# A change to a kernel

A Trainium2 kernel in Tile for eight cores. Each change is traced through the code before it is run; then its result is given, and at the end why.

## The inputs

From the reference program:

~~~python
D_MODEL = 1024
BATCH = 1
SEQ = 4096
DEPTH = 1
POOL_WIDTH = D_MODEL
POOL_WINDOWS = (2, 4, 8, 16)
N_POOL_GROUPS = len(POOL_WINDOWS)
POOL_GROUP_DIM = POOL_WIDTH // N_POOL_GROUPS
MLSTM_WIDTH = D_MODEL
N_HEADS = 4
HEAD_DIM = MLSTM_WIDTH // N_HEADS
QKV_BLOCK = 4
N_QKV_BLOCKS = MLSTM_WIDTH // QKV_BLOCK
CONV_K = 4
CHUNK = 128
MIX_WIDTH = POOL_WIDTH + MLSTM_WIDTH
IN_WIDTH = 2 * POOL_WIDTH + 3 * MLSTM_WIDTH
EPS = 1e-6
kernel_name = "hybrid_pool_mlstm_parallel_heads"
_first_inputs = setup_float32
_narrow_inputs = setup_float32
~~~

The reference program's inputs, by name, type and shape, before any split over the cores:

~~~text
x: bfloat16 [1, 4096, 1024]
norm_w: bfloat16 [1, 1024]
w_in: bfloat16 [1, 1024, 5120]
pool_w: bfloat16 [1, 4, 256, 256]
pool_scale: bfloat16 [1, 1024]
conv_w: bfloat16 [1, 4, 1024]
conv_b: bfloat16 [1, 1024]
w_q: bfloat16 [1, 256, 4, 4]
w_k: bfloat16 [1, 256, 4, 4]
w_v: bfloat16 [1, 256, 4, 4]
w_if: bfloat16 [1, 3072, 8]
b_if: bfloat16 [1, 8]
mh_norm_w: bfloat16 [1, 1024]
m_skip: bfloat16 [1, 1024]
w_out: bfloat16 [1, 2048, 1024]
final_norm_w: bfloat16 [1024]
~~~

## The kernel

This version passes the check below.

~~~python
import math
from contextlib import ExitStack
import concourse.bass as bass
import concourse.tile as tile
from concourse import mybir
from concourse.libnrt import PhysicalAddress, get_dma_mask_from_physical, logical_to_physical_core_id
ACT = mybir.ActivationFunctionType
ALU = mybir.AluOpType
BF = mybir.dt.bfloat16
F32 = mybir.dt.float32
ET = mybir.EngineType
D = 1024
ROWS = 512
HALO = 16
NT = 4
NH = 4
KT = 8
WINS = (2, 4, 8, 16)
EPS = 1e-6
GROUPS = [list(range(8))]
LN16 = math.log(16.0)
PK = 262
SIG, SIL, LNE = "sigmoid_and_others", "silu_and_others", "natural_log_exp_and_others"
def input_shard_spec():
    return {"x": (None, ("core_a", "core_b", "hbm"), None)}
def kernel(tc: tile.TileContext, ins: dict, outs: list) -> None:
    nc = tc.nc
    with ExitStack() as es:
        es.enter_context(
            tc.manual_schedule(engines={ET.PE, ET.Activation, ET.DVE, ET.Pool, ET.SP})
        )
        body(tc, nc, ins, outs, es)
def body(tc, nc, ins, outs, es):
    out = outs[0]
    x = ins["x"][0]
    w_in = ins["w_in"][0].rearrange("(k p) n -> p k n", p=128)
    w_out = ins["w_out"][0].rearrange("(k p) n -> p k n", p=128)
    V, S, T, G = nc.vector, nc.scalar, nc.tensor, nc.gpsimd
    cst = es.enter_context(tc.tile_pool(name="cst", bufs=1))
    per = es.enter_context(tc.tile_pool(name="per", bufs=1))
    rot = es.enter_context(tc.tile_pool(name="rot", bufs=2))
    pps = es.enter_context(tc.tile_pool(name="pps", bufs=8, space=bass.MemoryType.PSUM))
    def ps(shape, dt=F32):
        return pps.tile(shape, dt, tag="ps", name="ps")
    S.preload_act_table_set(SIG)
    xs_t = []
    def wblk(src):
        t = rot.tile([128, KT, 512], BF, tag="w", bufs=5, name="wb")
        h = KT // 2
        nc.sync.dma_start(out=t[:, 0:h, :], in_=src[:, 0:h, :])
        nc.sync.dma_start(out=t[:, h:KT, :], in_=src[:, h:KT, :])
        return t
    wb = {}
    def win(nm, i):
        c = {"px": 0, "pz": 1, "mx": 2, "mz": 3, "mo": 4}[nm] * D + i * 512
        wb[nm, i] = wblk(w_in[:, :, c : c + 512])
    def ldx(t):
        xt = per.tile([128, D], BF, name=f"x{t}")
        nc.sync.dma_start(out=xt[:], in_=x[t * 128 : (t + 1) * 128, :])
        xs_t.append(xt)
    nwT = cst.tile([128, KT], BF, name="nwT")
    vecs = cst.tile([64, 128], BF, name="vecs")
    ldx(0)
    ldx(1)
    w_mo0 = rot.tile([128, KT, 512], BF, tag="w", bufs=5, name="wb")
    wb["mo", 0] = w_mo0
    nc.sync.dma_start(out=w_mo0[:, 0:4, :], in_=w_in[:, 0:4, 4 * D : 4 * D + 512])
    with nc.allow_non_contiguous_dma(reason="small"):
        nc.sync.dma_start(out=nwT[:], in_=ins["norm_w"][0].rearrange("(k p) -> p k", p=128))
    ldx(2)
    nc.sync.dma_start(out=w_mo0[:, 4:8, :], in_=w_in[:, 4:8, 4 * D : 4 * D + 512])
    ldx(3)
    for row, nm in ((0, "conv_w"), (32, "conv_b"), (40, "pool_scale"), (48, "mh_norm_w"), (56, "m_skip")):
        if nm == "conv_w":
            nc.sync.dma_start(out=vecs[0:32, :], in_=ins[nm][0].rearrange("j (k p) -> (j k) p", p=128))
        else:
            nc.sync.dma_start(out=vecs[row : row + 8, :], in_=ins[nm][0].rearrange("(k p) -> k p", p=128))
    wsm = {}
    for nm in ("w_q", "w_k", "w_v"):
        t = cst.tile([128, KT, 4], BF, name=nm + "_s")
        nc.sync.dma_start(out=t[:], in_=ins[nm][0].rearrange("(k n) c d -> (n c) k d", n=32))
        wsm[nm] = t
    win("mo", 1)
    wif = cst.tile([128, 24, 8], BF, name="wif")
    nc.sync.dma_start(out=wif[:], in_=ins["w_if"][0].rearrange("(k p) g -> p k g", p=128))
    bi = cst.tile([36, 1], BF, name="bi")
    bsrc = ins["b_if"][0].rearrange("(g h) -> g h", h=4)
    nc.sync.dma_start(out=bi[0:4, :], in_=bsrc[0].unsqueeze(1))
    nc.sync.dma_start(out=bi[32:36, :], in_=bsrc[1].unsqueeze(1))
    win("mx", 0)
    win("mx", 1)
    win("pz", 0)
    pw = cst.tile([128, 4, 2, 256], BF, tag="pw", name="pw")
    nc.sync.dma_start(out=pw[:], in_=ins["pool_w"][0].rearrange("g (k p) d -> p g k d", p=128))
    zw = rot.tile([128, 512], BF, tag="xs", bufs=3, name="zw")
    V.memset(zw[:], 0.0)
    for _ in range(3):
        zp = ps([128, 512])
        for j in range(4):
            T.matmul(zp[:], lhsT=zw[:, 0:128], rhs=zw[:], start=(j == 0), stop=(j == 3))
    msk = cst.tile([128, 8], F32, name="msk")
    V.memset(msk[:], 1.0)
    V.memset(msk[:, 0:1], 0.0)
    pidv = V.partition_id()
    hm = cst.tile([128, 1], F32, name="hm")
    V.tensor_copy(out=hm[:], in_=msk[:, bass.ds(pidv, 1)])
    ihm = cst.tile([128, 1], F32, name="ihm")
    V.tensor_scalar(out=ihm[:], in0=hm[:], scalar1=-1.0, scalar2=1.0, op0=ALU.mult, op1=ALU.add)
    epsb = cst.tile([128, 1], F32, name="epsb")
    V.memset(epsb[:], EPS)
    ones4 = cst.tile([4, 128], F32, name="ones4")
    V.memset(ones4[:], 1.0)
    ident = cst.tile([128, 128], BF, name="ident")
    G.memset(ident[:], 0.0)
    eul = cst.tile([128, 1], F32, name="eul")
    G.memset(eul[:], math.e)
    mhalf = cst.tile([128, 1], F32, name="mhalf")
    G.memset(mhalf[:], -0.5)
    G.affine_select(
        out=ident[:], in_=ident[:], compare_op=ALU.not_equal, fill=1.0, base=0,
        pattern=[[-1, 128]], channel_multiplier=1,
    )
    ss = cst.tile([128, 5], F32, name="ss")
    rs = cst.tile([128, 5], F32, name="rs")
    bmask = cst.tile([128, 32], BF, name="bmask")
    def rms_stats(xt, n, c):
        jk = rot.tile([128, D], BF, tag="xs", bufs=3, name="jk")
        S.activation(out=jk[:n, :], in_=xt[:n, :], func=ACT.Square, accum_out=ss[:n, c : c + 1])
        G.tensor_scalar(
            out=rs[:n, c : c + 1], in0=ss[:n, c : c + 1], scalar1=1.0 / D, scalar2=EPS,
            op0=ALU.mult, op1=ALU.add,
        )
        G.tensor_tensor(out=rs[:n, c : c + 1], in0=rs[:n, c : c + 1], in1=mhalf[:n, :], op=ALU.pow)
    def rms_apply(xt, n, c):
        xn = rot.tile([128, D], BF, tag="xs", bufs=3, name="xn")
        V.tensor_scalar_mul(out=xn[:n, :], in0=xt[:n, :], scalar1=rs[:n, c : c + 1])
        return xn
    uT = per.tile([128, KT, HALO + ROWS], BF, tag="uT", name="uT")
    sg = per.tile([128, NT, D], BF, name="sg")
    def urow(t, k):
        return uT[:, k, HALO + t * 128 : HALO + (t + 1) * 128]
    def mo_proj(t, i):
        p = ps([128, 512])
        for k in range(KT):
            T.matmul(p[:], lhsT=urow(t, k), rhs=wb["mo", i][:, k, :], start=(k == 0), stop=(k == KT - 1))
        return p
    def mo_act(p, t, i):
        S.activation(out=sg[:, t, i * 512 : (i + 1) * 512], in_=p[:], func=ACT.Sigmoid)
    def trans_mm(xn, n):
        p = ps([128, KT, n], BF)
        for k in range(KT):
            T.transpose(p[:, k, :], xn[:n, k * 128 : (k + 1) * 128], ident[:n, :n])
        return p
    def trans_ev(p, n, c0):
        for h in range(2):
            V.tensor_mul(
                uT[:, h * 4 : h * 4 + 4, c0 : c0 + n], p[:, h * 4 : h * 4 + 4, :],
                nwT[:, h * 4 : h * 4 + 4].unsqueeze(2).to_broadcast([128, 4, n]),
            )
    rms_stats(xs_t[0], 128, 0)
    rms_stats(xs_t[1], 128, 1)
    xn = rms_apply(xs_t[0], 128, 0)
    tp0 = trans_mm(xn, 128)
    xn = rms_apply(xs_t[1], 128, 1)
    trans_ev(tp0, 128, HALO)
    tp1 = trans_mm(xn, 128)
    trans_ev(tp1, 128, HALO + 128)
    rms_stats(xs_t[2], 128, 2)
    p0 = mo_proj(0, 0)
    xn = rms_apply(xs_t[2], 128, 2)
    tp2 = trans_mm(xn, 128)
    trans_ev(tp2, 128, HALO + 256)
    rms_stats(xs_t[3], 128, 3)
    mo_act(p0, 0, 0)
    p1 = mo_proj(1, 0)
    xn = rms_apply(xs_t[3], 128, 3)
    tp3 = trans_mm(xn, 128)
    mo_act(p1, 1, 0)
    trans_ev(tp3, 128, HALO + 384)
    p2 = mo_proj(2, 0)
    mo_act(p2, 2, 0)
    p3 = mo_proj(3, 0)
    mo_act(p3, 3, 0)
    G.memset(bmask[:], 1.0)
    G.affine_select(
        out=bmask[:], in_=bmask[:], compare_op=ALU.is_ge, fill=0.0, base=0,
        pattern=[[-4, 32]], channel_multiplier=1,
    )
    G.affine_select(
        out=bmask[:], in_=bmask[:], compare_op=ALU.is_ge, fill=0.0, base=3,
        pattern=[[4, 32]], channel_multiplier=-1,
    )
    bd = {}
    for nm in ("w_q", "w_k", "w_v"):
        t = cst.tile([128, KT, 32, 4], BF, tag=nm + "_bd", name=nm + "_bd")
        G.tensor_tensor(
            out=t[:],
            in0=wsm[nm][:].unsqueeze(2).to_broadcast([128, KT, 32, 4]),
            in1=bmask[:].unsqueeze(1).unsqueeze(3).to_broadcast([128, KT, 32, 4]),
            op=ALU.mult,
        )
        bd[nm] = t[:].rearrange("p k n d -> p k (n d)")
    vT = cst.tile([128, 64], F32, name="vT")
    p = ps([128, 64], BF)
    T.transpose(p[:], vecs[:], ident[:64, :64])
    V.tensor_copy(out=vT[:], in_=p[:])
    convw = lambda j, k: vT[:, j * 8 + k : j * 8 + k + 1]
    convb = lambda k: vT[:, 32 + k : 33 + k]
    pscale = lambda k: vT[:, 40 + k : 41 + k]
    mhw = lambda k: vT[:, 48 + k : 49 + k]
    skipw = lambda k: vT[:, 56 + k : 57 + k]
    gx = cst.tile([128, KT, 36], BF, name="gx")
    gm = cst.tile([128, KT, 36], BF, name="gm")
    G.memset(gx[:], 0.0)
    G.memset(gm[:], 0.0)
    bdT = {}
    def fold_T(nm):
        p = ps([128, KT, 128], BF)
        for k in range(KT):
            T.transpose(p[:, k, :], bd[nm][:, k, :], ident[:])
        t = rot.tile([128, KT, 128], BF, tag="xs", bufs=3, name="bdT")
        S.copy(out=t[:], in_=p[:])
        bdT[nm] = t
    def fold_mm(dst, parts):
        p = ps([128, KT, 8])
        for k in range(KT):
            for j, (nm, o) in enumerate(parts):
                T.matmul(p[:, k, :], lhsT=bdT[nm][:, k, :], rhs=wif[:, o + k, :],
                         start=(j == 0), stop=(j == len(parts) - 1))
        V.tensor_copy(out=dst[:, :, 0:4], in_=p[:, :, 0:4])
        V.tensor_copy(out=dst[:, :, 32:36], in_=p[:, :, 4:8])
    mqk = cst.tile([128, KT, 128], BF, tag="w_q_bd", name="mqk")
    def fold_qk():
        for i in range(2):
            p = ps([128, 4, 128])
            for k in range(4):
                T.matmul(p[:, k, :], lhsT=bdT["w_q"][:, i * 4 + k, :], rhs=bdT["w_k"][:, i * 4 + k, :],
                         start=True, stop=True)
            V.tensor_copy(out=mqk[:, i * 4 : i * 4 + 4, :], in_=p[:])
    for t in range(NT):
        mo_act(mo_proj(t, 1), t, 1)
    S.preload_act_table_set(SIL)
    win("pz", 1)
    win("px", 0)
    Bd, Bo, Bh, Ch, Cl = {}, {}, {}, {}, {}
    corr = cst.tile([128, 4, HALO], F32, name="corr")
    G.memset(corr[:], 0.0)
    for g, w in enumerate(WINS):
        for t in range(w - 1):
            G.memset(corr[:, g, t : t + 1], float(w) / (t + 1) - 1.0)
    G.tensor_scalar(
        out=corr[:].rearrange("p g t -> p (g t)"), in0=corr[:].rearrange("p g t -> p (g t)"),
        scalar1=ihm[:, 0:1], scalar2=1.0, op0=ALU.mult, op1=ALU.mult,
    )
    for g, w in enumerate(WINS):
        b = cst.tile([128, 128], BF, name=f"Bd{g}")
        G.memset(b[:], 1.0 / w)
        G.affine_select(out=b[:], in_=b[:], compare_op=ALU.is_ge, fill=0.0, base=0,
                        pattern=[[1, 128]], channel_multiplier=-1)
        G.affine_select(out=b[:], in_=b[:], compare_op=ALU.is_ge, fill=0.0, base=w - 1,
                        pattern=[[-1, 128]], channel_multiplier=1)
        c32 = cst.tile([128, HALO], F32, tag="c32", bufs=2, name="c32")
        G.tensor_tensor(out=c32[:], in0=b[:, 0:HALO], in1=corr[:, g, :], op=ALU.mult)
        ch = cst.tile([128, HALO], BF, name=f"Ch{g}")
        G.tensor_copy(out=ch[:], in_=c32[:])
        cl_ = cst.tile([128, HALO], BF, name=f"Cl{g}")
        G.tensor_tensor(out=cl_[:], in0=c32[:], in1=ch[:], op=ALU.subtract)
        G.tensor_tensor(out=b[:], in0=b[:], in1=ident[:], op=ALU.subtract)
        bo = cst.tile([128, HALO], BF, name=f"Bo{g}")
        G.memset(bo[:], 1.0 / w)
        G.affine_select(out=bo[:], in_=bo[:], compare_op=ALU.is_ge, fill=0.0, base=w - 1 - 128,
                        pattern=[[-1, HALO]], channel_multiplier=1)
        bh = cst.tile([HALO, HALO], BF, name=f"Bh{g}")
        G.memset(bh[:], 1.0 / w)
        G.affine_select(out=bh[:], in_=bh[:], compare_op=ALU.is_ge, fill=0.0, base=w - 1 - HALO,
                        pattern=[[-1, HALO]], channel_multiplier=1)
        Bd[g], Bo[g], Bh[g], Ch[g], Cl[g] = b, bo, bh, ch, cl_
    identf = cst.tile([4, 4], F32, name="identf")
    G.tensor_copy(out=identf[:], in_=ident[0:4, 0:4])
    sel = cst.tile([4, 4, 128], BF, name="sel")
    G.tensor_copy(out=sel[:], in_=identf[:].unsqueeze(2).to_broadcast([4, 4, 128]))
    def proj_T(wt, mcol):
        p = ps([128, ROWS])
        for k in range(KT):
            T.matmul(p[:], lhsT=wt[:, k, mcol * 128 : (mcol + 1) * 128], rhs=uT[:, k, HALO:],
                     start=(k == 0), stop=(k == KT - 1))
        return p
    mxs = per.tile([128, KT * (HALO + ROWS)], BF, tag="mxs", name="mxs")
    mxT = mxs[:].rearrange("p (k s) -> p k s", k=KT)
    xcT = per.tile([128, KT, ROWS], BF, tag="xcT", name="xcT")
    yp = per.tile([128, KT, ROWS], BF, name="yp")
    def conv(m):
        acc = rot.tile([128, ROWS], F32, tag="f2", bufs=4, name="acc")
        V.tensor_scalar(out=acc[:], in0=mxT[:, m, HALO:], scalar1=convw(3, m), scalar2=convb(m),
                        op0=ALU.mult, op1=ALU.add)
        for j in (2, 1, 0):
            V.scalar_tensor_tensor(
                out=acc[:], in0=mxT[:, m, HALO - 3 + j : HALO - 3 + j + ROWS],
                scalar=convw(j, m), in1=acc[:], op0=ALU.mult, op1=ALU.add,
            )
        return acc
    def gather8(dst, src):
        with tc.collective(replica_groups=GROUPS, shared_outs=[dst[:]], sems=1) as cc:
            inc = cc.remote_dma_broadcast_einops(
                dst[:], src[:], remote_sem=cc.sems[0], repeat="R p f -> S p R f"
            )
            cc.wait_inc(cc.sems[0], inc, acquire=[dst[:]])
    mxe = per.tile([128, 8, KT * 4], BF, name="mxe")
    mxh = per.tile([128, KT * 4], BF, name="mxh")
    pxs = per.tile([128, KT * HALO], BF, name="pxs")
    before = (pidv + 7) % 8
    G.memset(mxT[:, :, 0:HALO], 0.0)
    prev = None
    for i in range(2):
        for mm in range(4):
            m = i * 4 + mm
            p = proj_T(wb["mx", i], mm)
            S.copy(out=mxT[:, m, HALO:], in_=p[:])
            if prev is not None:
                S.activation(out=xcT[:, m - 1, :], in_=prev[:], func=ACT.Silu)
            prev = conv(m)
            if m == 3:
                fold_T("w_q")
                fold_T("w_k")
            if m == 4:
                fold_T("w_v")
            if m == 6:
                fold_mm(gx, (("w_q", 0), ("w_k", 8)))
            if m == 7:
                fold_mm(gm, (("w_v", 16),))
                fold_qk()
    win("px", 1)
    win("mz", 0)
    G.tensor_copy(out=mxh[:].rearrange("p (k s) -> p k s", k=KT), in_=mxT[:, :, HALO + ROWS - 4 :])
    gather8(mxe, mxh)
    def conv_head():
        V.tensor_scalar_mul(
            out=mxT[:, :, HALO - 4 : HALO],
            in0=mxe[:, bass.ds(before, 1), :].rearrange("p o (k s) -> p (o k) s", k=KT), scalar1=hm[:, 0:1],
        )
        hd = cst.tile([128, 2, KT, 3], F32, name="hd")
        cw = lambda j: vT[:, j * 8 : j * 8 + 8].unsqueeze(2).to_broadcast([128, KT, 3])
        for j in (3, 2, 1, 0):
            V.tensor_mul(hd[:, 0 if j == 3 else 1], mxT[:, :, HALO - 3 + j : HALO + j], cw(j))
            V.tensor_add(hd[:, 0], hd[:, 0], cw(4) if j == 3 else hd[:, 1])
        S.activation(out=xcT[:, :, 0:3], in_=hd[:, 0], func=ACT.Silu)
    qT = per.tile([128, KT, ROWS], BF, tag="qT", name="qT")
    B1 = per.tile([128, KT, ROWS], BF, name="B1")
    kr = per.tile([128, 4 * D], BF, name="kr")
    krow = kr[:].rearrange("p (t d) -> p t d", t=NT)
    A1 = per.tile([128, KT, ROWS], BF, name="A1")
    V1 = per.tile([128, NT, NH, 257], BF, name="V1")
    swv = per.tile([128, 5120], BF, name="swv")
    wV = swv[:, 0 : NT * NH * 257].rearrange("p (t h e) -> p t h e", t=NT, h=NH)
    send1 = per.tile([128, 8, PK], BF, tag="pk1", name="send1")
    recv1 = per.tile([128, 8, PK], BF, tag="pk2", name="recv1")
    send2 = per.tile([128, 8, PK], BF, tag="pk4", name="send2")
    G.memset(V1[:, :, :, 256:257], 1.0)
    G.memset(send1[:, :, 256:258], 0.0)
    G.memset(send2[:, 0, 0:258], 0.0)
    G.memset(send2[:, :, 256:PK], 0.0)
    cols = cst.tile([128, NT, 3, 4], F32, name="cols")
    cmB = cst.tile([128, NH, ROWS], BF, name="cmB")
    acol = cst.tile([128, NT, 4], F32, name="acol")
    wcol = cst.tile([128, NT, 4], F32, name="wcol")
    def vrows(t, i):
        p = ps([128, 512])
        for mm in range(4):
            m = i * 4 + mm
            T.matmul(p[:, mm * 128 : (mm + 1) * 128], lhsT=mxT[:, m, HALO + t * 128 : HALO + (t + 1) * 128],
                     rhs=bd["w_v"][:, m, :], start=True, stop=True)
        S.copy(out=V1[:, t, 2 * i : 2 * i + 2, 0:256], in_=p[:].rearrange("p (h e) -> p h e", h=2))
    for m in range(KT):
        p = proj_T(wb["pz", m // 4], m % 4)
        if m == 1:
            S.activation(out=xcT[:, 7, :], in_=prev[:], func=ACT.Silu)
        S.activation(out=yp[:, m, :], in_=p[:], func=ACT.Silu)
        vrows(m // 2, m % 2)
        if m == 3:
            win("mz", 1)
        if m == 6:
            conv_head()
    S.preload_act_table_set(LNE)
    wo = {}
    def ldwo(kh, i):
        wo[kh, i] = wblk(w_out[:, kh * 8 : (kh + 1) * 8, i * 512 : (i + 1) * 512])
    ldwo(0, 0)
    gp = ps([36, ROWS])
    for m in range(KT):
        T.matmul(gp[:], lhsT=gm[:, m, :], rhs=mxT[:, m, HALO:], start=(m == 0), stop=False)
    for m in range(KT):
        T.matmul(gp[:], lhsT=gx[:, m, :], rhs=xcT[:, m, :], start=False, stop=(m == KT - 1))
    bif = cst.tile([36, 1], F32, name="bif")
    V.tensor_copy(out=bif[0:4, :], in_=bi[0:4, :])
    V.tensor_copy(out=bif[32:36, :], in_=bi[32:36, :])
    g_i = rot.tile([4, ROWS], F32, tag="f2", bufs=4, name="g_i")
    g_f = rot.tile([4, ROWS], F32, tag="f2", bufs=4, name="g_f")
    g_l = rot.tile([4, ROWS], F32, tag="f2", bufs=4, name="g_l")
    g_b = rot.tile([4, ROWS], F32, tag="f2", bufs=4, name="g_b")
    V.tensor_scalar_add(out=g_f[:], in0=gp[32:36, :], scalar1=bif[32:36, 0:1])
    V.tensor_scalar_add(out=g_i[:], in0=gp[0:4, :], scalar1=bif[0:4, 0:1])
    S.activation(out=g_l[:], in_=g_f[:], func=ACT.Abs)
    S.activation(out=g_l[:], in_=g_l[:], func=ACT.Exp, scale=-1.0)
    S.activation(out=g_l[:], in_=g_l[:], func=ACT.Ln, bias=1.0)
    V.scalar_tensor_tensor(out=g_f[:], in0=g_f[:], scalar=0.0, in1=g_l[:], op0=ALU.min, op1=ALU.subtract)
    V.tensor_tensor_scan(
        out=g_b[:], data0=ones4[:, 0:1].to_broadcast([4, ROWS]), data1=g_f[:], initial=0.0,
        op0=ALU.mult, op1=ALU.add,
    )
    V.tensor_sub(g_i[:], g_i[:], g_b[:])
    cm = cst.tile([4, ROWS], BF, name="cm")
    V.tensor_tensor_scan(out=cm[:], data0=g_i[:], data1=g_i[:], initial=-1.0e30, op0=ALU.max, op1=ALU.max)
    dg = cst.tile([4, 2, 4], F32, name="dg")
    V.tensor_scalar_mul(out=dg[:, 0, :], in0=identf[:], scalar1=g_b[:, ROWS - 1 : ROWS])
    cml = cst.tile([4, 1], F32, name="cml")
    V.tensor_copy(out=cml[:], in_=cm[:, ROWS - 1 : ROWS])
    V.tensor_scalar_mul(out=dg[:, 1, :], in0=identf[:], scalar1=cml[:])
    def qk(m):
        p = ps([128, ROWS])
        T.matmul(p[:], lhsT=mqk[:, m, :], rhs=xcT[:, m, :], start=True, stop=True)
        S.copy(out=qT[:, m, :], in_=p[:])
    def krows(t, i):
        p = ps([128, 512], BF)
        for mm in range(4):
            m = i * 4 + mm
            T.transpose(p[:, mm * 128 : (mm + 1) * 128], xcT[:, m, t * 128 : (t + 1) * 128], ident[:])
        (V.tensor_copy if i == 0 else S.copy)(out=krow[:, t, i * 512 : (i + 1) * 512], in_=p[:])
    pxr = mxs[:, 0 : NT * D].rearrange("p (t d) -> p t d", t=NT)
    pxh = per.tile([128, D], BF, tag="xh", name="pxh")
    def px_rows(t, i, cp_=S.copy):
        p = ps([128, 512])
        for k in range(KT):
            T.matmul(p[:], lhsT=urow(t, k), rhs=wb["px", i][:, k, :], start=(k == 0), stop=(k == KT - 1))
        cp_(out=pxr[:, t, i * 512 : (i + 1) * 512], in_=p[:])
    def px_send():
        p = ps([128, KT, HALO])
        for m in range(KT):
            T.matmul(p[:, m, :], lhsT=pxr[:, 3, m * 128 : (m + 1) * 128], rhs=ident[:, 128 - HALO : 128],
                     start=True, stop=True)
        V.tensor_copy(out=pxs[:], in_=p[:].rearrange("p k s -> p (k s)"))
        pxe = rot.tile([128, 8, KT * HALO], BF, tag="f2", bufs=4, name="pxe")
        gather8(pxe, pxs)
        return pxe
    def px_recv(pxe):
        V.tensor_scalar_mul(out=pxs[:], in0=pxe[:, bass.ds(before, 1), :].rearrange("p o f -> p (o f)"),
                            scalar1=hm[:, 0:1])
        p = ps([HALO, KT, 128], BF)
        for m in range(KT):
            T.transpose(p[:, m, :], pxs[:, m * HALO : (m + 1) * HALO], ident[:])
        S.copy(out=pxh[:HALO, :], in_=p[:].rearrange("p m c -> p (m c)"))
    for m in range(2):
        qk(m)
    px_rows(3, 0)
    for m in range(2, 4):
        qk(m)
    px_rows(3, 1)
    for m in range(4, 6):
        qk(m)
    cp = ps([128, NT, 2, 4])
    cp2 = ps([128, NT, 4], BF)
    for t in range(NT):
        for j, src in enumerate((g_i, g_b)):
            T.transpose(cp[:, t, j, :], src[:, t * 128 : (t + 1) * 128], identf[:])
        T.transpose(cp2[:, t, :], cm[:, t * 128 : (t + 1) * 128], ident[:4, :4])
    pg = ps([128, 2, 4])
    T.matmul(pg[:].rearrange("p a h -> p (a h)"), lhsT=ones4[:, 0:128], rhs=dg[:].rearrange("p a h -> p (a h)"),
             start=True, stop=True)
    GA = cst.tile([128, 2, 4], F32, name="GA")
    V.tensor_copy(out=GA[:], in_=pg[:])
    V.tensor_copy(out=cols[:, :, 0:2, :], in_=cp[:])
    V.tensor_scalar_add(out=acol[:], in0=cols[:, :, 0, :], scalar1=-LN16)
    V.tensor_sub(wcol[:], acol[:], GA[:, 1, :].unsqueeze(1).to_broadcast([128, NT, 4]))
    S.activation(out=wcol[:], in_=wcol[:], func=ACT.Exp)
    for t in range(NT):
        for i in range(2):
            krows(t, i)
    pxe = px_send()
    px_rows(0, 0)
    for m in range(6, 8):
        qk(m)
    for h in (0, 1):
        for t in range(NT):
            V.tensor_scalar_mul(out=wV[:, t, h, :], in0=V1[:, t, h, :], scalar1=wcol[:, t, h : h + 1])
    for t in range(NT):
        G.tensor_scalar(out=wV[:, t, 3, :], in0=V1[:, t, 3, :], scalar1=wcol[:, t, 3:4], scalar2=1.0,
                        op0=ALU.mult, op1=ALU.mult)
    V.tensor_copy(out=cols[:, :, 2, :], in_=cp2[:])
    for j, c in ((1, 258), (0, 260)):
        V.tensor_copy(
            out=send1[:, :, c : c + 2].bitcast(F32).rearrange("p (h e) f -> p h (e f)", h=4),
            in_=GA[:, j, :].unsqueeze(2).to_broadcast([128, 4, 2]),
        )
    px_rows(1, 0)
    for t in range(NT):
        V.tensor_scalar_mul(out=wV[:, t, 2, :], in0=V1[:, t, 2, :], scalar1=wcol[:, t, 2:3])
    for h in range(NH):
        for dh in range(2):
            p = ps([128, 257])
            for t in range(NT):
                T.matmul(p[:], lhsT=krow[:, t, h * 256 + dh * 128 : h * 256 + (dh + 1) * 128],
                         rhs=wV[:, t, h, :], start=(t == 0), stop=(t == NT - 1))
            S.copy(out=send1[:, 2 * h + dh, 0:257], in_=p[:])
        if h == 1:
            px_recv(pxe)
    def a2a(dst, src):
        with tc.collective(replica_groups=GROUPS, shared_outs=[dst[:]], sems=1) as cc:
            inc = cc.remote_dma_broadcast_einops(
                dst[:], src[:], remote_sem=cc.sems[0], rearrange="R p S f -> S p R f"
            )
            cc.wait_inc(cc.sems[0], inc, acquire=[dst[:]])
    a2a(recv1, send1)
    S.preload_act_table_set(SIL)
    def mz(m):
        p = proj_T(wb["mz", m // 4], m % 4)
        S.activation(out=A1[:, m, :], in_=p[:], func=ACT.Silu)
        V.scalar_tensor_tensor(out=B1[:, m, :], in0=xcT[:, m, :], scalar=skipw(m), in1=A1[:, m, :],
                               op0=ALU.mult, op1=ALU.mult)
        V.tensor_scalar_mul(out=A1[:, m, :], in0=A1[:, m, :], scalar1=mhw(m))
    def cmb(h):
        p = ps([128, ROWS])
        T.matmul(p[:], lhsT=sel[:, h, :], rhs=cm[:], start=True, stop=True)
        V.tensor_copy(out=cmB[:, h, :], in_=p[:])
    st = cst.tile([128, 8, 2], F32, name="st")
    mp = cst.tile([128, 9], F32, name="mp")
    sA = cst.tile([128, 8], F32, name="sA")
    sG = cst.tile([128, 8], F32, name="sG")
    mx8 = cst.tile([128, 8], F32, name="mx8")
    dec = cst.tile([128, 2, 8], F32, name="dec")
    recv2 = per.tile([128, 8, PK], BF, tag="pk1", name="recv2")
    def owner_gates():
        V.memset(mp[:, 0:1], 0.0)
        V.tensor_copy(out=st[:], in_=recv1[:, :, 258:262].bitcast(F32))
        V.tensor_copy(out=sA[:], in_=st[:, :, 0])
        V.tensor_copy(out=sG[:], in_=st[:, :, 1])
        V.tensor_tensor_scan(out=mp[:, 1:9], data0=sA[:], data1=sG[:], initial=0.0, op0=ALU.max, op1=ALU.add)
        V.tensor_max(mx8[:], mp[:, 0:8], sA[:])
        V.tensor_sub(dec[:, 1, :], sA[:], mx8[:])
        V.tensor_sub(dec[:, 0, :], mp[:, 0:8], mx8[:])
        V.tensor_copy(out=send2[:, :, 258:260].bitcast(F32), in_=mp[:, 0:8].unsqueeze(2))
        G.tensor_tensor(out=dec[:, 1, 0:7], in0=eul[:].to_broadcast([128, 7]), in1=dec[:, 1, 0:7], op=ALU.pow)
        G.tensor_tensor(out=dec[:, 0, 1:7], in0=eul[:].to_broadcast([128, 6]), in1=dec[:, 0, 1:7], op=ALU.pow)
    sc_t, cl_t = {}, {}
    def own_scale(r):
        sc_t[r] = rot.tile([128, 257], F32, tag="pst", bufs=4, name="sc")
        S.activation(out=sc_t[r][:], in_=recv1[:, r, 0:257], func=ACT.Copy, scale=dec[:, 1, r : r + 1])
    def own_step(r):
        if r == 0:
            cl_t[r] = sc_t[r]
        else:
            cl_t[r] = rot.tile([128, 257], F32, tag="hh", bufs=4, name="cl")
            V.scalar_tensor_tensor(out=cl_t[r][:], in0=cl_t[r - 1][:], scalar=dec[:, 0, r : r + 1], in1=sc_t[r][:],
                                   op0=ALU.mult, op1=ALU.add)
        G.tensor_copy(out=send2[:, r + 1, 0:257], in_=cl_t[r][:])
    mz(0)
    cmb(0)
    cmb(1)
    owner_gates()
    mz(1)
    cmb(2)
    cmb(3)
    mz(2)
    for r in range(3):
        own_scale(r)
        own_step(r)
    mz(3)
    for r in range(3, 7):
        own_scale(r)
        own_step(r)
    a2a(recv2, send2)
    mz(4)
    mz(5)
    mz(6)
    dts = {}
    def pool_d(m, cp_):
        g = m // 2
        c = slice(m * 128, (m + 1) * 128)
        p = ps([128, ROWS])
        for t in range(NT):
            o = t * 128
            T.matmul(p[:, o : o + 128], lhsT=pxr[:, t, c], rhs=Bd[g][:], start=True, stop=False)
            if t == 0:
                T.matmul(p[:, 0:HALO], lhsT=pxh[:HALO, c], rhs=Bh[g][:], start=False, stop=False)
                T.matmul(p[:, 0:HALO], lhsT=pxr[:, 0, c], rhs=Ch[g][:], start=False, stop=False)
                T.matmul(p[:, 0:HALO], lhsT=pxr[:, 0, c], rhs=Cl[g][:], start=False, stop=True)
            else:
                T.matmul(p[:, o : o + HALO], lhsT=pxr[:, t - 1, c], rhs=Bo[g][:], start=False, stop=True)
        dts[m] = rot.tile([128, ROWS], BF, tag="dT", bufs=4, name="dt_")
        cp_(out=dts[m][:], in_=p[:])
    def pool_y(g):
        for mo in range(2):
            py = ps([128, ROWS])
            for kk in range(2):
                T.matmul(py[:], lhsT=pw[:, g, kk, mo * 128 : (mo + 1) * 128], rhs=dts[2 * g + kk][:],
                         start=(kk == 0), stop=(kk == 1))
            c = 2 * g + mo
            V.scalar_tensor_tensor(out=yp[:, c, :], in0=py[:], scalar=pscale(c), in1=yp[:, c, :],
                                   op0=ALU.mult, op1=ALU.mult)
    mz(7)
    S.preload_act_table_set(LNE)
    mpr = cst.tile([128, 4], F32, name="mpr")
    V.tensor_copy(
        out=mpr[:].unsqueeze(2),
        in_=recv2[:].rearrange("p (h e) f -> p h e f", h=4)[:, :, 0, 258:260].bitcast(F32),
    )
    enm = cst.tile([128, NT, 4], F32, name="enm")
    V.tensor_max(enm[:], cols[:, :, 2, :], mpr[:].unsqueeze(1).to_broadcast([128, NT, 4]))
    V.tensor_add(enm[:], enm[:], cols[:, :, 1, :])
    S.activation(out=enm[:], in_=enm[:], func=ACT.Exp, scale=-1.0)
    soff = [0, 512, 896, 1152]
    sw = lambda h, j: swv[:, h * 1280 + soff[j] : h * 1280 + soff[j] + 512 - 128 * j]
    Mbs = {}
    qb = lambda m: kr[:].rearrange("p (k s) -> p k s", k=KT)[:, m, :]
    Mfs = {}
    def wmax(h):
        Mfs[h] = rot.tile([128, ROWS], F32, tag="f2", bufs=4, name="Mb")
        V.tensor_scalar_max(out=Mfs[h][:], in0=cmB[:, h, :], scalar1=mpr[:, h : h + 1])
    def wexp(h):
        Mb = Mfs[h]
        beta = rot.tile([128, ROWS], BF, tag="beta", bufs=4, name="beta")
        for j in range(NT):
            S.activation(out=sw(h, j), in_=Mb[:, j * 128 :], func=ACT.Exp, scale=-1.0,
                         bias=acol[:, j, h : h + 1])
            G.affine_select(out=sw(h, j)[:, 0:128], in_=sw(h, j)[:, 0:128], compare_op=ALU.is_ge, fill=0.0,
                            base=0, pattern=[[1, 128]], channel_multiplier=-1)
        S.activation(out=beta[:], in_=Mb[:], func=ACT.Exp, scale=-1.0, bias=mpr[:, h : h + 1])
        Mbs[h] = beta
    def scores(h):
        for j in range(NT):
            n = ROWS - 128 * j
            sp = ps([128, n])
            for dh in range(2):
                T.matmul(sp[:], lhsT=xcT[:, 2 * h + dh, j * 128 : (j + 1) * 128],
                         rhs=qT[:, 2 * h + dh, j * 128 :], start=(dh == 0), stop=(dh == 1))
            V.tensor_mul(sw(h, j), sp[:], sw(h, j))
    def qbeta(h):
        for dh in range(2):
            G.tensor_tensor(out=qb(2 * h + dh), in0=qT[:, 2 * h + dh, :], in1=Mbs[h][:], op=ALU.mult)
    outv = out[0].rearrange("(r t p) d -> t p r d", r=8, t=NT)
    lnst = {}
    def o_mm(t, h):
        op_ = ps([128, 257])
        for j in range(t + 1):
            T.matmul(op_[:], lhsT=sw(h, j)[:, (t - j) * 128 : (t - j + 1) * 128],
                     rhs=V1[:, j, h, :], start=(j == 0), stop=False)
        for dh in range(2):
            T.matmul(op_[:], lhsT=qb(2 * h + dh)[:, t * 128 : (t + 1) * 128],
                     rhs=recv2[:, 2 * h + dh, 0:257], start=False, stop=(dh == 1))
        return op_
    lnp = {}
    def ln_a(t, ops):
        den = rot.tile([128, 4], F32, tag="den", bufs=2, name="den")
        for h in range(NH):
            S.activation(out=den[:, h : h + 1], in_=ops[h][:, 256:257], func=ACT.Abs)
        V.tensor_max(den[:], den[:], enm[:, t, :])
        V.reciprocal(out=den[:], in_=den[:])
        mv = rot.tile([128, 4, 2], F32, tag="mv", bufs=2, name="mv")
        bs = rot.tile([128, 4, 6], F32, tag="bs", bufs=2, name="bs")
        hhs = []
        for h in range(NH):
            hh = rot.tile([128, 257], F32, tag="hh", bufs=4, name="hh")
            V.scalar_tensor_tensor(out=hh[:, 0:256], in0=ops[h][:, 0:256], scalar=den[:, h : h + 1],
                                   in1=sg[:, t, h * 256 : (h + 1) * 256], op0=ALU.mult, op1=ALU.mult)
            hhs.append(hh)
        for h in range(NH):
            V.bn_stats(out=bs[:, h, :], in_=hhs[h][:, 0:256])
        for h in range(NH):
            V.bn_aggr(out=mv[:, h, :], in_=bs[:, h, :])
        lnp[t] = (hhs, mv)
    def ln_r(t):
        mv = lnp[t][1]
        rsd = rot.tile([128, 4], F32, tag="rsd", bufs=2, name="rsd")
        S.activation(out=rsd[:], in_=mv[:, :, 1], func=ACT.Ln, bias=epsb[:])
        S.activation(out=rsd[:], in_=rsd[:], func=ACT.Exp, scale=-0.5)
        lnp[t] += (rsd,)
    def ln_b(t, on_act=2):
        hhs, mv, rsd = lnp[t]
        hn = rot.tile([128, D], BF, tag="xs", bufs=3, name="hn")
        nmr = rot.tile([128, 4], F32, tag="nmr", bufs=2, name="nmr")
        V.scalar_tensor_tensor(out=nmr[:], in0=mv[:, :, 0], scalar=-1.0, in1=rsd[:], op0=ALU.mult, op1=ALU.mult)
        for h in range(NH):
            o = hn[:, h * 256 : (h + 1) * 256]
            if h >= NH - on_act:
                S.activation(out=o, in_=hhs[h][:, 0:256], func=ACT.Identity, scale=rsd[:, h : h + 1], bias=nmr[:, h : h + 1])
            else:
                V.tensor_scalar(out=o, in0=hhs[h][:, 0:256], scalar1=mv[:, h, 0:1], scalar2=rsd[:, h : h + 1],
                                op0=ALU.subtract, op1=ALU.mult)
        lnst[t] = hn
    def tp_mm(t):
        tp = ps([128, KT, 128], BF)
        for k in range(KT):
            T.transpose(tp[:, k, :], lnst[t][:, k * 128 : (k + 1) * 128], ident[:])
        return tp
    def mix(t, tp):
        for hf in range(2):
            if hf == 1 and t > 0:
                out_st(t - 1, 0)
            a1s = A1[:, hf * 4 : hf * 4 + 4, t * 128 : (t + 1) * 128]
            V.tensor_mul(a1s, tp[:, hf * 4 : hf * 4 + 4, :], a1s)
            V.tensor_add(a1s, a1s, B1[:, hf * 4 : hf * 4 + 4, t * 128 : (t + 1) * 128])
        if t > 0:
            out_st(t - 1, 1)
    def op_pool(t, i, ks=range(8), po=None):
        po = po or ps([128, 512])
        for k in ks:
            T.matmul(po[:], lhsT=yp[:, k, t * 128 : (t + 1) * 128], rhs=wo[0, i][:, k, :],
                     start=(k == 0), stop=False)
        return po
    def op_ml(t, i, po):
        for k in range(8):
            T.matmul(po[:], lhsT=A1[:, k, t * 128 : (t + 1) * 128], rhs=wo[1, i][:, k, :],
                     start=False, stop=(k == 7))
    osq_t, oh_t = {}, {}
    def out_acc(t, i, po):
        if i == 0:
            osq_t[t] = rot.tile([128, 2], F32, tag="osq", bufs=2, name="osq")
            oh_t[t] = []
        o = rot.tile([128, 512], F32, tag="f2", bufs=4, name="o")
        V.tensor_add(o[:], po[:], xs_t[t][:, i * 512 : (i + 1) * 512])
        jk = rot.tile([128, 512], BF, tag="W", bufs=1, name="jk2")
        S.activation(out=jk[:], in_=o[:], func=ACT.Square, accum_out=osq_t[t][:, i : i + 1])
        oh_t[t].append(o)
    CH3 = ((0, 512), (512, 256), (768, 256))
    def pool_last(c, w):
        t = NT - 1
        po = ps([128, w])
        for k in range(8):
            T.matmul(po[:], lhsT=yp[:, k, t * 128 : (t + 1) * 128],
                     rhs=wo[0, c // 512][:, k, c % 512 : c % 512 + w], start=(k == 0), stop=False)
        T.matmul(po[:], lhsT=ident[:], rhs=xs_t[t][:, c : c + w], start=False, stop=False)
        return po
    def out_last(po):
        t = NT - 1
        osq = rot.tile([128, 4], F32, tag="osq4", bufs=1, name="osq4")
        bs_ = rot.tile([128, 2], F32, tag="osb", bufs=1, name="osb")
        orr = rot.tile([128, 1], F32, tag="orr", bufs=2, name="orr")
        for j, (c, w) in enumerate(CH3):
            for k in range(8):
                T.matmul(po[j][:], lhsT=A1[:, k, t * 128 : (t + 1) * 128],
                         rhs=wo[1, c // 512][:, k, c % 512 : c % 512 + w], start=False, stop=(k == 7))
            jk = rot.tile([128, 512], BF, tag="W", bufs=1, name="jk2")
            S.activation(out=jk[:, 0:w], in_=po[j][:], func=ACT.Square, accum_out=osq[:, j : j + 1])
        V.tensor_add(bs_[:, 0:1], osq[:, 0:1], osq[:, 1:2])
        V.tensor_scalar(out=bs_[:, 1:2], in0=bs_[:, 0:1], scalar1=1.0 / D, scalar2=EPS, op0=ALU.mult, op1=ALU.add)
        S.activation(out=orr[:], in_=osq[:, 2:3], func=ACT.Ln, scale=1.0 / D, bias=bs_[:, 1:2])
        S.activation(out=orr[:], in_=orr[:], func=ACT.Exp, scale=-0.5)
        for j, c, o, w in ((0, 0, 0, 256), (0, 256, 256, 256), (1, 0, 512, 256), (2, 0, 768, 256)):
            V.scalar_tensor_tensor(out=xs_t[t][:, o : o + w], in0=po[j][:, c : c + w], scalar=orr[:, 0:1],
                                   in1=fwb[:, o : o + w], op0=ALU.mult, op1=ALU.mult)
        on_t.append(xs_t[t])
    def out_fin(t):
        osq = osq_t[t]
        orr = rot.tile([128, 1], F32, tag="orr", bufs=2, name="orr")
        V.tensor_add(orr[:], osq[:, 0:1], osq[:, 1:2])
        S.activation(out=orr[:], in_=orr[:], func=ACT.Ln, scale=1.0 / D, bias=epsb[:])
        S.activation(out=orr[:], in_=orr[:], func=ACT.Exp, scale=-0.5)
        orr_t[t] = orr
        on_t.append(xs_t[t])
    orr_t = {}
    def out_st(t, i):
        V.scalar_tensor_tensor(out=xs_t[t][:, i * 512 : (i + 1) * 512], in0=oh_t[t][i][:], scalar=orr_t[t][:, 0:1],
                               in1=fwb[:, i * 512 : (i + 1) * 512], op0=ALU.mult, op1=ALU.mult)
    on_t = []
    ops0 = []
    px_rows(2, 0)
    ldwo(0, 1)
    for h in range(NH):
        wmax(h)
    px_rows(0, 1, V.tensor_copy)
    wexp(0)
    px_rows(1, 1, V.tensor_copy)
    wexp(1)
    qbeta(0)
    px_rows(2, 1, V.tensor_copy)
    ldwo(1, 0)
    ldwo(1, 1)
    wexp(2)
    qbeta(1)
    scores(0)
    pool_d(0, V.tensor_copy)
    pool_d(1, V.tensor_copy)
    wexp(3)
    qbeta(2)
    qbeta(3)
    scores(1)
    pool_y(0)
    pool_d(2, S.copy)
    pool_d(3, S.copy)
    scores(2)
    pool_y(1)
    scores(3)
    pool_d(4, S.copy)
    pool_d(5, S.copy)
    for h in range(NH):
        ops0.append(o_mm(0, h))
    ln_a(0, ops0)
    pool_d(6, S.copy)
    pool_d(7, S.copy)
    pool_y(2)
    pool_y(3)
    fwb = cst.tile([128, D], BF, tag="pw", name="fwb")
    nc.sync.dma_start(out=fwb[:], in_=ins["final_norm_w"][:].partition_broadcast(128))
    ln_r(0)
    ln_b(0)
    for t in range(NT):
        if t < 3:
            if t == 0:
                po = [op_pool(t, 0, range(6)), op_pool(t, 1, range(6))]
                op_pool(t, 0, range(6, 8), po[0])
                op_pool(t, 1, range(6, 8), po[1])
            else:
                po = [op_pool(t, 0), op_pool(t, 1)]
            tp = tp_mm(t)
            nx = [o_mm(t + 1, h) for h in range(NH)]
        else:
            po = [pool_last(*CH3[0])]
            tp = tp_mm(t)
            po += [pool_last(*c) for c in CH3[1:]]
        mix(t, tp)
        if t < 3:
            op_ml(t, 0, po[0])
            op_ml(t, 1, po[1])
            ln_a(t + 1, nx)
            ln_r(t + 1)
            out_acc(t, 0, po[0])
            ln_b(t + 1, 2)
            out_acc(t, 1, po[1])
            out_fin(t)
        else:
            out_last(po)
    pieces = [(t, c, 512) for t in range(2) for c in (0, 512)]
    pieces += [(t, c, 256) for t in (2, 3) for c in range(0, D, 256)]
    dpool = es.enter_context(tc.tile_pool(name="gath", bufs=1, space=bass.MemoryType.DRAM))
    gath = dpool.tile([8 * ROWS, D], BF, name="gath", addr_space="Local")
    gv = gath[:].rearrange("(r t p) d -> t r p d", r=8, t=NT)
    ov = out[0].rearrange("(r t p) d -> t r p d", r=8, t=NT)
    land = {}
    for n, tg in (((2, 0), "uT"), ((2, 1), "mxs"), ((3, 0), "xcT"), ((3, 1), "qT")):
        land[n] = per.tile([128, 8, 512], BF, tag=tg, name=f"land{n[0]}{n[1]}")
    with tc.collective(
        replica_groups=GROUPS, shared_outs=[gath[:]] + [b[:] for b in land.values()], sems=len(pieces)
    ) as cc:
        for arm in tc.SwitchCoreId([ET.Pool, ET.SP]):
            base = arm.logical - arm.logical % 8
            r = arm.logical % 8
            phys = [logical_to_physical_core_id(base + j, arm.node_id_4) for j in range(8)]
            dst = PhysicalAddress.from_phys(phys[0], node_id=arm.node_id_4)
            total = sum(bin(get_dma_mask_from_physical(q, phys[0])).count("1") for q in phys[1:])
            if r == 0:
                cc.wait_entry_barrier(synchronizes=[gath[:]] + [b[:] for b in land.values()])
            own = lambda t, c, w: nc.sync.dma_start(out=ov[t][0][:, c : c + w], in_=on_t[t][:, c : c + w])
            for n, (t, c, w) in enumerate(pieces):
                ld = land.get((t, c // 512))
                lc = slice(c % 512, c % 512 + w)
                if r == 0:
                    if t == 3 and c == 0:
                        own(t, 0, 512)
                        own(t, 512, 512)
                    got = gv[t][1:, :, c : c + w] if ld is None else ld[:, 1:, lc]
                    cc.wait_inc(cc.sems[n], total, acquire=[got])
                    if ld is None:
                        nc.sync.dma_start(out=ov[t][1:, :, c : c + w], in_=got)
                    else:
                        nc.sync.dma_start(out=ov[t][1:, :, c : c + w].rearrange("r p d -> p r d"), in_=got)
                    if t < 3 and c + w == D:
                        own(t, 0, D)
                    continue
                there = gv[t][r][:, c : c + w] if ld is None else ld[:, r, lc]
                cc.remote_dma(
                    there, on_t[t][:, c : c + w], remote_sem=cc.sems[n],
                    pid=dst.pnc, routing_id=dst.rid,
                    dma_engine_mask=get_dma_mask_from_physical(phys[r], phys[0]),
                )
~~~

## The check

Each version is built for the chip and then run in the instruction-level simulator with its race detector on. The run must end, and the outputs must be finite and agree with the reference within bounds. A version can fail by a data race, a semaphore race, a deadlock, NaN or inf, wrong values, a read of memory that it has not written, or a refusal by the build. The simulator fills memory that was never written with NaN and refuses most reads of bytes that still belong to an earlier tile. Tile gives a tile its slot at its first write; tiles of one tag take their slots in the order in which the code first writes them, while other ready work may be reordered; a deadlock over slots is found when the kernel is built. The race detector takes semaphore waits and drains, with what follows from them, as order. Queue order serves between TensorE's matmuls and transposes, except in the row-tile case below; on another engine it does not order a compute instruction's write after an earlier compute instruction's read, whatever the distance. It also counts as data races, when nothing orders them, two engines on one PSUM bank and 32-partition quadrant, reads included; two matmuls from different row tiles of one tiling mode into one bank and quadrant; and two Pool instructions in which different Q7 cores both read or both write the same 16 partitions, the cores being counted from each operand's start partition. A wait on an engine's compute instruction covers its earlier compute instructions. Most reads of SBUF or PSUM bytes last written under another tensor's name are refused, padding included.

## Change 1, to the kernel above

~~~diff
--- before.py
+++ after.py
@@ -89,9 +89,13 @@
     nc.sync.dma_start(out=bi[32:36, :], in_=bsrc[1].unsqueeze(1))
     win("mx", 0)
     win("mx", 1)
-    win("pz", 0)
+    A1 = per.tile([128, KT, ROWS], BF, name="A1")
+    pid = nc.sync.partition_id()
+    wps = A1[:, 2:4, :].rearrange("p a s -> p (a s)")
+    nc.sync.dma_start(out=wps.unsqueeze(1), in_=w_in[:, bass.ds(pid, 1), 0:D])
     pw = cst.tile([128, 4, 2, 256], BF, tag="pw", name="pw")
     nc.sync.dma_start(out=pw[:], in_=ins["pool_w"][0].rearrange("g (k p) d -> p g k d", p=128))
+    win("pz", 0)
     zw = rot.tile([128, 512], BF, tag="xs", bufs=3, name="zw")
     V.memset(zw[:], 0.0)
     for _ in range(3):
@@ -236,12 +240,12 @@
             for k in range(4):
                 T.matmul(p[:, k, :], lhsT=bdT["w_q"][:, i * 4 + k, :], rhs=bdT["w_k"][:, i * 4 + k, :],
                          start=True, stop=True)
-            V.tensor_copy(out=mqk[:, i * 4 : i * 4 + 4, :], in_=p[:])
+            S.copy(out=mqk[:, i * 4 : i * 4 + 4, :], in_=p[:])
     for t in range(NT):
         mo_act(mo_proj(t, 1), t, 1)
     S.preload_act_table_set(SIL)
     win("pz", 1)
-    win("px", 0)
+    wb["px", 0] = rot.tile([128, KT, 512], BF, tag="w", bufs=5, name="wpx0")
     Bd, Bo, Bh, Ch, Cl = {}, {}, {}, {}, {}
     corr = cst.tile([128, 4, HALO], F32, name="corr")
     G.memset(corr[:], 0.0)
@@ -305,6 +309,19 @@
                 dst[:], src[:], remote_sem=cc.sems[0], repeat="R p f -> S p R f"
             )
             cc.wait_inc(cc.sems[0], inc, acquire=[dst[:]])
+    def fold_px():
+        p = ps([128, KT, 128], BF)
+        for k in range(KT):
+            T.transpose(p[:, k, :], wps[:, k * 128 : (k + 1) * 128], ident[:])
+        wt = A1[:, 4:6, :].rearrange("p a s -> p (a s)").rearrange("p (k r) -> p k r", k=KT)
+        S.copy(out=wt, in_=p[:])
+        for i in range(2):
+            p = ps([128, 2, 256])
+            for g in range(2):
+                for kk in range(2):
+                    T.matmul(p[:, g, :], lhsT=wt[:, 4 * i + 2 * g + kk, :], rhs=pw[:, 2 * i + g, kk, :],
+                             start=(kk == 0), stop=(kk == 1))
+            S.copy(out=A1[:, i, :], in_=p[:].rearrange("p g d -> p (g d)"))
     mxe = per.tile([128, 8, KT * 4], BF, name="mxe")
     mxh = per.tile([128, KT * 4], BF, name="mxh")
     pxs = per.tile([128, KT * HALO], BF, name="pxs")
@@ -319,17 +336,27 @@
             if prev is not None:
                 S.activation(out=xcT[:, m - 1, :], in_=prev[:], func=ACT.Silu)
             prev = conv(m)
+            if m == 1:
+                fold_px()
             if m == 3:
                 fold_T("w_q")
                 fold_T("w_k")
             if m == 4:
                 fold_T("w_v")
+                wb["px", 1] = rot.tile([128, KT, 512], BF, tag="w", bufs=5, name="wpx1")
+                with tc.collective(
+                    replica_groups=GROUPS, shared_outs=[wb["px", 0][:], wb["px", 1][:]], sems=2
+                ) as cc:
+                    for j in range(2):
+                        inc = cc.remote_dma_broadcast_einops(
+                            wb["px", j][:], A1[:, j, :], remote_sem=cc.sems[j], repeat="R p f -> S p R f"
+                        )
+                        cc.wait_inc(cc.sems[j], inc, acquire=[wb["px", j][:]])
             if m == 6:
                 fold_mm(gx, (("w_q", 0), ("w_k", 8)))
             if m == 7:
                 fold_mm(gm, (("w_v", 16),))
                 fold_qk()
-    win("px", 1)
     win("mz", 0)
     G.tensor_copy(out=mxh[:].rearrange("p (k s) -> p k s", k=KT), in_=mxT[:, :, HALO + ROWS - 4 :])
     gather8(mxe, mxh)
@@ -348,7 +375,6 @@
     B1 = per.tile([128, KT, ROWS], BF, name="B1")
     kr = per.tile([128, 4 * D], BF, name="kr")
     krow = kr[:].rearrange("p (t d) -> p t d", t=NT)
-    A1 = per.tile([128, KT, ROWS], BF, name="A1")
     V1 = per.tile([128, NT, NH, 257], BF, name="V1")
     swv = per.tile([128, 5120], BF, name="swv")
     wV = swv[:, 0 : NT * NH * 257].rearrange("p (t h e) -> p t h e", t=NT, h=NH)
@@ -454,8 +480,12 @@
     for m in range(2, 4):
         qk(m)
     px_rows(3, 1)
-    for m in range(4, 6):
+    for m in range(4, 8):
         qk(m)
+    pxe = px_send()
+    for t in range(NT):
+        for i in range(2):
+            krows(t, i)
     cp = ps([128, NT, 2, 4])
     cp2 = ps([128, NT, 4], BF)
     for t in range(NT):
@@ -471,13 +501,7 @@
     V.tensor_scalar_add(out=acol[:], in0=cols[:, :, 0, :], scalar1=-LN16)
     V.tensor_sub(wcol[:], acol[:], GA[:, 1, :].unsqueeze(1).to_broadcast([128, NT, 4]))
     S.activation(out=wcol[:], in_=wcol[:], func=ACT.Exp)
-    for t in range(NT):
-        for i in range(2):
-            krows(t, i)
-    pxe = px_send()
     px_rows(0, 0)
-    for m in range(6, 8):
-        qk(m)
     for h in (0, 1):
         for t in range(NT):
             V.tensor_scalar_mul(out=wV[:, t, h, :], in0=V1[:, t, h, :], scalar1=wcol[:, t, h : h + 1])
@@ -570,8 +594,7 @@
     mz(4)
     mz(5)
     mz(6)
-    dts = {}
-    def pool_d(m, cp_):
+    def pool_d(m):
         g = m // 2
         c = slice(m * 128, (m + 1) * 128)
         p = ps([128, ROWS])
@@ -584,19 +607,8 @@
                 T.matmul(p[:, 0:HALO], lhsT=pxr[:, 0, c], rhs=Cl[g][:], start=False, stop=True)
             else:
                 T.matmul(p[:, o : o + HALO], lhsT=pxr[:, t - 1, c], rhs=Bo[g][:], start=False, stop=True)
-        dts[m] = rot.tile([128, ROWS], BF, tag="dT", bufs=4, name="dt_")
-        cp_(out=dts[m][:], in_=p[:])
-    def pool_y(g):
-        for mo in range(2):
-            py = ps([128, ROWS])
-            for kk in range(2):
-                T.matmul(py[:], lhsT=pw[:, g, kk, mo * 128 : (mo + 1) * 128], rhs=dts[2 * g + kk][:],
-                         start=(kk == 0), stop=(kk == 1))
-            c = 2 * g + mo
-            V.scalar_tensor_tensor(out=yp[:, c, :], in0=py[:], scalar=pscale(c), in1=yp[:, c, :],
-                                   op0=ALU.mult, op1=ALU.mult)
-    mz(7)
-    S.preload_act_table_set(LNE)
+        V.scalar_tensor_tensor(out=yp[:, m, :], in0=p[:], scalar=pscale(m), in1=yp[:, m, :],
+                               op0=ALU.mult, op1=ALU.mult)
     mpr = cst.tile([128, 4], F32, name="mpr")
     V.tensor_copy(
         out=mpr[:].unsqueeze(2),
@@ -661,6 +673,9 @@
             V.scalar_tensor_tensor(out=hh[:, 0:256], in0=ops[h][:, 0:256], scalar=den[:, h : h + 1],
                                    in1=sg[:, t, h * 256 : (h + 1) * 256], op0=ALU.mult, op1=ALU.mult)
             hhs.append(hh)
+        lnp[t] = (hhs, mv, bs)
+    def ln_s(t):
+        hhs, mv, bs = lnp[t]
         for h in range(NH):
             V.bn_stats(out=bs[:, h, :], in_=hhs[h][:, 0:256])
         for h in range(NH):
@@ -776,27 +791,24 @@
     wexp(2)
     qbeta(1)
     scores(0)
-    pool_d(0, V.tensor_copy)
-    pool_d(1, V.tensor_copy)
+    pool_d(0)
+    pool_d(1)
     wexp(3)
     qbeta(2)
     qbeta(3)
     scores(1)
-    pool_y(0)
-    pool_d(2, S.copy)
-    pool_d(3, S.copy)
+    pool_d(2)
+    pool_d(3)
     scores(2)
-    pool_y(1)
+    pool_d(4)
     scores(3)
-    pool_d(4, S.copy)
-    pool_d(5, S.copy)
     for h in range(NH):
         ops0.append(o_mm(0, h))
+    pool_d(5)
     ln_a(0, ops0)
-    pool_d(6, S.copy)
-    pool_d(7, S.copy)
-    pool_y(2)
-    pool_y(3)
+    pool_d(6)
+    ln_s(0)
+    pool_d(7)
     fwb = cst.tile([128, D], BF, tag="pw", name="fwb")
     nc.sync.dma_start(out=fwb[:], in_=ins["final_norm_w"][:].partition_broadcast(128))
     ln_r(0)
@@ -820,6 +832,7 @@
             op_ml(t, 0, po[0])
             op_ml(t, 1, po[1])
             ln_a(t + 1, nx)
+            ln_s(t + 1)
             ln_r(t + 1)
             out_acc(t, 0, po[0])
             ln_b(t + 1, 2)
~~~

### Trace

1. The diff, hunk by hunk.
   - `A1` is created early. `wps = A1[:, 2:4, :]` is loaded from `w_in[:, bass.ds(pid, 1), 0:D]`. `win("pz", 0)` moves behind the `pw` load.
   - The `mqk` evacuation moves to `S.copy`. `win("px", 0)` becomes a bare tile under tag "w".
   - `fold_px` is added: PSUM tag "ps", `A1[:, 4:6]` and `A1[:, 0:2]`.
   - `fold_px()` is called at m == 1. At m == 4 a collective with two semaphores fills `wb["px", 0]` and `wb["px", 1]`. `win("px", 1)` goes.
   - The old `A1` line goes. `qk(6)`, `qk(7)`, `px_send` and `krows` move ahead of the `cp` transposes.
   - `pool_d` writes `yp` directly. `dts`, `pool_y`, `mz(7)` and `S.preload_act_table_set(LNE)` are removed.
   - `ln_a` is split into `ln_a` and `ln_s`. The call list near the end changes, and the loop gains `ln_s(t + 1)`.

2. The `wps` load. `A1[:, 2:4, :]` is 2 × 512 columns, so `wps.unsqueeze(1)` is [128, 1, 1024]. The source is one k-tile by 1024 columns, the same shape. The "px" columns of `win` start at 0 and span 0..1023, so core r gets rows r·128..r·128+127 of that block. Shapes and bytes agree.

3. `fold_px`. The first `ps` tile is [128, 8, 128] bf16, 2048 bytes, one bank. Trip k = 0 transposes columns 0..127, k = 4 columns 512..639, k = 7 columns 896..1023. `wt` is `A1[:, 4:6]` viewed [128, 8, 128]. For i = 0, g = 0 the matmuls use `wt` 0 and 1 with `pw[:, 0, 0]` and `pw[:, 0, 1]`; for i = 1, g = 1 they use `wt` 6 and 7 with `pw[:, 3, ·]`. The output is [128, 2, 256] fp32, 2048 bytes. Does the second group's `start` disturb the first in the same bank? The Trainium skill's PSUM page says `first_mm` clears bits over the bank and quadrants, not data. Group g = 0 has already issued its kk = 1 matmul when g = 1 starts, so no partial sum is left open. The data stays.

4. Is the algebra right? Pooling mixes time rows and `pool_w` mixes columns inside a group of 256, so the two commute. Output tile m uses `Bd[m // 2]`, the group of its own columns. The halo rows in `pxh` come from `pxr`, which is folded as well. `pscale(m)` replaces `pscale(2 * g + mo)`, the same index. The values are meant to agree.

5. Tag "w" with five slots. First writes in order are mo0, mo1, mx0, mx1, pz0, then pz1, px0, px1, mz0, mz1, wo tiles. pz1 needs mo0, last read by `mo_proj(3, 0)`. px0 needs mo1, last read by `mo_proj(3, 1)`. px1 needs mx0, whose last `proj_T` is at m = 3; the collective is written at m == 4. mz0 follows mx1, finished at m = 7. mz1 is loaded at m == 3 of the pz loop, after pz0's last read. Could a slot wait form a cycle? Each release stands earlier in the code than the new first write, so no cycle shows.

6. The collective. `A1[:, j, :]` is [128, 512] and `wb["px", j]` is [128, 8, 512], matching `"R p f -> S p R f"` as in `gather8`, with each core's rows landing at its own k index. Each broadcast has its own semaphore, `cc.sems[0]` and `cc.sems[1]`, and its own `wait_inc` with `acquire`. The wait inside the collective helper is not printed; nothing printed shows two streams sharing a count.

7. Moving `px_send` ahead of the `cp` transposes. `pxe` takes tag "f2", four slots, while `g_i` and `g_b` are still to be read by those transposes. Can it be stuck behind them? The four live tiles are first written in the order `g_f`, `g_i`, `g_l`, `g_b`. `g_f` is last read by the `g_b` scan and `g_l` by the `scalar_tensor_tensor` before it, both well ahead. The oldest slot, `g_f`'s, is therefore free. The next f2 writers, `wmax`, come after the `cp` reads and `px_recv`. `px_send` reads `pxr[:, 3]`, written by `px_rows(3, 0)` and `px_rows(3, 1)` just above. `qk(6)` and `qk(7)` read `xcT`, complete after the pz loop.

8. New operands in `pool_d`. VectorE reads one PSUM tensor `p`, an SBUF pointer scalar and `yp`, and writes bf16 to SBUF: one PSUM input, allowed. `pw` is last read in `fold_px`, so `fwb` on the same tag has an earlier release than before. `lnp[t] = (hhs, mv, bs)` unpacks as three in `ln_s`; the unchanged tail then stores `(hhs, mv)` before `ln_r` adds `rsd`. Both `ln_s(0)` and `ln_s(t + 1)` precede their `ln_r`.

9. The removed lines `mz(7)` and `S.preload_act_table_set(LNE)`. Is `mz(7)` called anywhere else? The calls that remain are `mz(0)` to `mz(6)`. The hunk headers leave no room for a hidden line: the hunk at 584 shrinks 19 to 8, and the next starts at 661 against 673, exactly the accumulated offset of 12. The call-list hunk, 27 to 24, holds `pool_d`, `ln_s` and no call of `mz`. So `mz(7)` never runs.

10. Who then writes `A1[:, 7, :]` and `B1[:, 7, :]`? `mz(m)` writes plane m only, so planes 0..6. The new writes into `A1` cover planes 0, 1 (folded weights), 2, 3 (`wps`) and 4, 5 (`wt`). Plane 7 has none. `B1` is written by `mz` alone. Each has its own name in pool `per`, bufs=1, shared with no printed tile.

11. The first read: for t = 0 in `mix`, hf = 1, `a1s = A1[:, 4:8, 0:128]`, and `V.tensor_mul(a1s, tp[:, 4:8, :], a1s)` reads plane 7. Then `V.tensor_add(..., B1[:, 4:8, 0:128])` reads plane 7 of `B1`. Both planes were never written. hf = 0 (planes 0..3) is clean; t = 3 repeats the fault.

12. The dropped LNE preload alone costs no correctness by the printed lines: the skill's ScalarE page says a compiler pass places a load before every activation that needs one.

13. Weighing. The fold, slots, `f2` reuse and collective trace clean. The missing `mz(7)` is certain on every schedule and on all eight cores: `mix(0, tp)` reads plane 7 of `A1`, then of `B1`, with no writer. The forecast is failure by a read of never-written memory.

Verdict before the run: it reads memory that it has not written, or goes out of bounds (chance of passing: 3 in 100).

### Result

The version read memory that it had not written, or went out of bounds.

~~~text
concourse.bass_interp.WorkerFailure: Worker process crashed during simulation: 1 (exit code 1), 2 (exit code 1), 3 (exit code 1), 4 (exit code 1), 5 (exit code 1), 6 (exit code 1), 7 (exit code 1), 8 (exit code 1)
Worker 1 raised RuntimeError: Attempt to read data for sbuf tensor A1_148 (id: 21) accessed memory that's partially uninitialized
(The other workers' errors are in this exception's `raised`, and on stderr.)
~~~

## Trying a fix

Steps 9 to 11 of the trace found this fault. The message's `A1_148` is the tile `A1`: without `mz(7)`, its plane 7 has no writer when `mix(0, tp)` reads `A1[:, 4:8, 0:128]`. The crash of workers 1 to 8 fits code that every core runs.

~~~diff
--- before.py
+++ after.py
@@ -595,4 +595,6 @@
     mz(5)
     mz(6)
+    mz(7)
+    S.preload_act_table_set(LNE)
     def pool_d(m):
         g = m // 2
~~~

`mz(7)` fills plane 7 of `A1` and of `B1` before `mix` reads them; the table preload deleted with it returns behind the last Silu. Its weight slot holds `mz1`, and its PSUM tile is released at once. The remaining risk is a fault hidden behind the crash: the order of the weight broadcast against the reuse of `A1` planes 0 and 1, or the rounding of the folded weights. These look sound in the code. Chance of passing: 85 in 100.

The patched version passed the check.

The pass confirms that, with plane 7 of `A1` and of `B1` written before `mix`, this check finds nothing more; the patched version was not run on a chip. The patch cures the fault and gives up no part of the fold. `mz(7)` is what supplies the planes. The `S.preload_act_table_set(LNE)` line does not touch the fault, and no run tested it alone. Any place after `mz(6)` and before `mix(0, tp)` would write the planes in time.

## Why change 1 failed

The rule that decides the case is the check's: a VectorE read of memory that the version has not written fails. Before the change the call `mz(7)`, written between `pool_y` and the table preload, protected `mix`; it was deleted together with the helper above it.

A chip would be harmed too (not run): plane 7 would hold whatever SBUF held, and `op_ml` at k = 7 adds its product into every output column of token tiles 0 to 2, `out_last` into those of tile 3.

The trace in hindsight. The forecast before the run was right. Steps 9 to 11 decided it: the hunk-offset count, the writers of plane 7, then the read in `mix` at hf = 1.

The slots of tag "w" played no part in the failure: `wb["px", 0]` and `wb["px", 1]` are first written by the collective at m == 4, before `win("mz", 0)`, and each new tile of tag "w" is first written after the last read of the tile whose slot it takes.

The patched version keeps the fold, the slots and the collective, which settles those doubts for the simulator only.

To carry over. When a change deletes calls, beside a removed helper or anywhere else, check that everything they wrote and that is still read has another writer before the read: for a per-index writer such as `mz(m)`, list the indices still called and compare them with the planes that later slices read.
